# A change to a kernel

A Trainium2 kernel in Tile. Each change is traced through the code before it is run; then its result is given, and at the end why.

## The inputs

From the reference program:

~~~python
D_MODEL = 1024
BATCH = 1
SEQ = 1024
DEPTH = 2
BLOCK = 128
N_META = 16
PAD = BLOCK - N_META
EPS = 1e-6
HEAD_DIM = 64
SWA_HEADS = 8
SWA_KV_HEADS = 2
SWA_GROUP = SWA_HEADS // SWA_KV_HEADS
WINDOW = 128
SB_HEADS = 4
SB_SUB = 64
GLA_HEADS = 4
GLA_DK = 32
GLA_DV = 64
GLA_GATE_RANK = 16
GLA_TAU = 16.0
GLA_CHUNK = 16
SWA_WIDTH = SWA_HEADS * HEAD_DIM
SB_WIDTH = SB_HEADS * HEAD_DIM
GLA_WIDTH = GLA_HEADS * GLA_DV
MIX_WIDTH = SWA_WIDTH + SB_WIDTH + GLA_WIDTH
SWA_KV_WIDTH = SWA_KV_HEADS * HEAD_DIM
GLA_K_WIDTH = GLA_HEADS * GLA_DK
IN_COLS = (SWA_WIDTH + 2 * SWA_KV_WIDTH) + 3 * SB_WIDTH + (2 * GLA_K_WIDTH + GLA_WIDTH + GLA_GATE_RANK + GLA_WIDTH)
PEER_HEADS = 8
N_KEYS = 64
N_EXPERTS = N_KEYS * N_KEYS
PEER_DK = 256
PEER_HALF = PEER_DK // 2
PEER_TOPK = 16
kernel_name = "hymba_swa_stickbreak_gla_peer"
_drawn_inputs = setup_inputs
def setup_inputs(seed: int = 0) -> dict:
    key = jax.random.key(seed)
    ks = jax.random.split(key, 18)
    nrm = jax.random.normal
    f32 = jnp.float32
    return {
        "x": nrm(ks[0], (BATCH, SEQ, D_MODEL), f32),
        "meta_tokens": nrm(ks[1], (N_META, D_MODEL), f32),
        "attn_norm": 1.0 + 0.02 * nrm(ks[2], (DEPTH, D_MODEL), f32),
        "w_in": nrm(ks[3], (DEPTH, D_MODEL, IN_COLS), f32) * D_MODEL ** -0.5,
        "attn_sinks": 0.5 * nrm(ks[4], (DEPTH, SWA_HEADS), f32),
        "gla_gate_w2": nrm(ks[5], (DEPTH, GLA_GATE_RANK, GLA_K_WIDTH), f32) * GLA_GATE_RANK ** -0.5,
        "gla_gate_b": 0.1 * nrm(ks[6], (DEPTH, GLA_K_WIDTH), f32),
        "swa_out_norm": 1.0 + 0.02 * nrm(ks[7], (DEPTH, SWA_WIDTH), f32),
        "sb_out_norm": 1.0 + 0.02 * nrm(ks[8], (DEPTH, SB_WIDTH), f32),
        "gla_out_norm": 1.0 + 0.02 * nrm(ks[9], (DEPTH, GLA_WIDTH), f32),
        "w_out": nrm(ks[10], (DEPTH, MIX_WIDTH, D_MODEL), f32) * MIX_WIDTH ** -0.5,
        "ffn_norm": 1.0 + 0.02 * nrm(ks[11], (DEPTH, D_MODEL), f32),
        "peer_w_q": nrm(ks[12], (DEPTH, D_MODEL, PEER_HEADS * PEER_DK), f32) * D_MODEL ** -0.5,
        "peer_sub_keys": nrm(ks[13], (DEPTH, PEER_HEADS, 2, N_KEYS, PEER_HALF), f32) * PEER_HALF ** -0.5,
        "peer_u": nrm(ks[14], (DEPTH, N_EXPERTS, D_MODEL), f32) * D_MODEL ** -0.5,
        "peer_v": nrm(ks[15], (DEPTH, N_EXPERTS, D_MODEL), f32) * PEER_TOPK ** -0.5,
        "final_norm": 1.0 + 0.02 * nrm(ks[16], (D_MODEL,), f32),
    }
def setup_inputs(seed=0):
    import zlib
    import numpy as np
    out = dict(_drawn_inputs(seed))
    spreads = {}
    factors = {'attn_sinks': 64.0,
     'gla_gate_b': 2.862,
     'swa_out_norm': 9.594,
     'sb_out_norm': 11.098,
     'gla_out_norm': 18.236,
     'ffn_norm': 10.199,
     'final_norm': 23.303}
    for name, (base, spread) in spreads.items():
        noise = np.random.default_rng([zlib.crc32(name.encode()), seed]).standard_normal(out[name].shape)
        drawn = base * np.exp(spread * noise) if base else spread * noise
        out[name] = __import__('jax').numpy.asarray(drawn.astype(out[name].dtype))
    for name, factor in factors.items():
        out[name] = (out[name] * factor).astype(out[name].dtype)
    return out
~~~

## The kernel

This version passes the check below. Parts that the changes do not touch are left out, as marked.

~~~python
import contextlib
import itertools
import numpy as np
import concourse.bacc as _bacc
import concourse.bass as bass
import concourse.tile as tile
from concourse import mybir
from concourse._compat import with_exitstack
from concourse.bass_utils import run_bass_kernel_spmd as _run
from concourse.masks import make_identity
F32 = mybir.dt.float32
F32R = mybir.dt.float32r
F16 = mybir.dt.float16
BF16 = mybir.dt.bfloat16
U32 = mybir.dt.uint32
AF = mybir.ActivationFunctionType
ALU = mybir.AluOpType
AX = mybir.AxisListType
DEPTH = 2
BUD = 0.3
LAG = 1
EVERY = 24
HQ = 5
GLAG = 2
PR = 17
PEND = 29
QE = 31
WIDE = True
D = 1024
KT = 8
META = 16
T = 1024 + META
NEG = -1.0e30
EPS = 1e-6
GSC = float(2 ** 15)
STARTS = [0, 16, 24, 32, 40, 44, 48, 52] + list(range(56, 64))
# ... lines 37 to 39 left out
        self.meta = c0 < META
# ... lines 41 to 52 left out
def tile_trunk(ctx, tc, h0, w_pk, wgate, w2, glab, w_out, wqT, keysT, u_pk, v_w, sinks,
               n_attn, n_ffn, n_mix, n_fin, out):
    nc = tc.nc
    ACT, DVE, POOL, PE, SP = nc.scalar, nc.vector, nc.gpsimd, nc.tensor, nc.sync
    const = ctx.enter_context(tc.tile_pool(name="const", bufs=1))
    dram = ctx.enter_context(tc.tile_pool(name="scr", bufs=1, space=bass.MemoryType.DRAM))
    psum = ctx.enter_context(tc.tile_pool(name="ps", bufs=1, space=bass.MemoryType.PSUM))
    G_EL, HW = 32 * 528, KT * 272
    SPAN = [("qaT", 1088), ("qbT", 544), ("qcT", 272), ("kcT", 272), ("cum", 272), ("gr", 544), ("vc", 768), ("gl", 272)]
    place = {}
    NG = 10
    def lay(ar, plan, o, lim=None):
        for t, e, b in plan:
            e = (e + 7) // 8 * 8
            at = place.setdefault(t, [ar, [], 0])[1]
            while len(at) < b and (lim is None or o + e <= lim):
                at.append(o)
                o += e
        return o
    r0 = lay(0, [("whi", 1024, 2), ("wlo", 1024, 2), ("ah", 272, 4), ("al", 272, 4)], 0)
    HA, HB, HC = r0, r0 + HW, r0 - HW
    MIX = (r0 + 2 * HW, r0 + 3 * HW)
# ... lines 75 to 104 left out
    arenas = [const.tile([128, end_r], F32R, name="arena_r"), const.tile([128, max(end_p, end_a)], F32, name="arena")]
    wide = [("sel", 2), ("pc", 1), ("pp", 1), ("pmt", 1), ("osq", 1)]
    def widen():
        o = place["qaT0"][1][0]
        for t, n in wide:
            for i in range(n):
                place[t][1].append(o)
                o += 512
        assert o <= place["gl0"][1][0]
    def narrow():
        for t, n in wide:
            del place[t][1][-n:]
    def sb(shape, dt, tag, bufs=1):
        pl = place[tag]
        off = pl[1][pl[2] % len(pl[1])]
        pl[2] += 1
        n = 1
        for x in shape[1:]:
            n *= x
        words = (n * (2 if dt in (F16, BF16) else 4) + 3) // 4
        assert (dt == F32R) == (pl[0] == 0), tag
        a = arenas[pl[0]][0:shape[0], off:off + words]
        if dt not in (F32, F32R):
            a = a.bitcast(dt)
        a = a[:, 0:n]
        if len(shape) == 3:
            a = a.rearrange("p (a b) -> p a b", b=shape[2])
        elif len(shape) == 4:
            a = a.rearrange("p (a b c) -> p a b c", b=shape[2], c=shape[3])
        elif len(shape) == 5:
            a = a.rearrange("p (a b c d) -> p a b c d", b=shape[2], c=shape[3], d=shape[4])
        return a
    banks = [psum.tile([128, 512], F32, tag=f"b{i}", name=f"b{i}", bufs=1) for i in range(8)]
    rings = {}
    def set_rings(**kw):
        for tag, bs in kw.items():
            rings[tag] = [bs, 0]
    def ps1(tag="a"):
        r = rings[tag]
        r[1] += 1
        return banks[r[0][(r[1] - 1) % len(r[0])]]
    set_rings(d=(0, 1), o=(2,), a=(3, 4, 5, 6, 7), h=(0, 1, 6, 7), g=(2, 3), v=(4, 5, 6, 7, 2, 3))
    ident = const.tile([128, 128], F32, name="ident")
    make_identity(nc, ident)
    ident16 = const.tile([128, 128], F16, name="ident16")
    DVE.tensor_copy(ident16, ident)
    identb = const.tile([128, 128], BF16, name="identb")
    DVE.tensor_copy(identb, ident)
    ones = const.tile([128, 128], F32, name="ones")
    DVE.memset(ones, 1.0)
    zb = const.tile([128, 128], BF16, name="zb")
    DVE.memset(zb, 0.0)
    zf = const.tile([128, 1], F32, name="zf")
    DVE.memset(zf, 0.0)
    mc = const.tile([128, 128], F32, name="mc")
    POOL.affine_select(out=mc, in_=ones, pattern=[[1, 128]], compare_op=ALU.is_ge, fill=0.0, base=0,
                       channel_multiplier=-1)
    mp = const.tile([128, 128], F32, name="mp")
# ... lines 163 to 166 left out
    tri = const.tile([128, 128], U32, name="tri")
    DVE.tensor_copy(tri, trif)
    gm = const.tile([128, 16, 8], F32, name="gm")
# ... lines 170 to 174 left out
    blk2 = const.tile([128, 2], F32, name="blk2")
# ... lines 176 to 178 left out
    ind32 = const.tile([128, 32], F32, name="ind32")
# ... lines 180 to 185 left out
    rstA = const.tile([128, 272], F32, name="rstA")
    DVE.memset(rstA, 1.0)
    DVE.memset(rstA[:, 16:272].rearrange("p (b t) -> p b t", t=128)[:, :, 0:1], 0.0)
    mhalf = const.tile([128, 16], F32, name="mhalf")
    DVE.memset(mhalf, -0.5)
    g_attn = const.tile([128, DEPTH, KT], F32, name="g_attn")
    g_ffn = const.tile([128, DEPTH, KT], F32, name="g_ffn")
    g_mix = const.tile([128, DEPTH, KT], F32, name="g_mix")
    g_fin = const.tile([128, KT], F32, name="g_fin")
    sink_b = const.tile([128, DEPTH, 8], F32, name="sink_b")
    glab_sb = const.tile([128, DEPTH], F32, name="glab_sb")
    w2s = const.tile([32, DEPTH, 128], F32, name="w2s")
    def load_constants():
        SP.dma_start(w2s[0:16], w2.rearrange("l r c -> r l c"))
        SP.dma_start(w2s[16:32], w2.rearrange("l r c -> r l c"))
        SP.dma_start(glab_sb, glab)
        SP.dma_start(g_mix, n_mix)
        SP.dma_start(sink_b, sinks.rearrange("l h -> (l h)").unsqueeze(0).to_broadcast([128, 16]).rearrange(
            "p (l h) -> p l h", l=DEPTH))
        SP.dma_start(g_ffn, n_ffn)
        SP.dma_start(g_fin, n_fin)
    hv = [None] + [[dram.tile([128, T], F32, name=f"h{v}_{k}", tag=f"h{v}_{k}") for k in range(KT)]
# ... lines 208 to 210 left out
    def hload(ver, k, sp):
        ht = sb([128, 528], F32, "ht", 4)
        SP.dma_start(ht[:, 0:sp.w], hv[ver][k][:, sp.c0:sp.c1])
        return ht
    def hsq(ver, k, sp, ht):
        acc = sqs[ver][:, sp.c0:sp.c1]
        if k == 0:
            ACT.activation(acc, ht[:, 0:sp.w], AF.Square)
        else:
            sq = sb([128, 528], F32, "nsq", 2)
            ACT.activation(sq[:, 0:sp.w], ht[:, 0:sp.w], AF.Square)
            POOL.tensor_tensor(acc, acc, sq[:, 0:sp.w], op=ALU.add)
    def hupdate(ver, k, sp, ht, ps):
        w = sp.w
        DVE.tensor_tensor(ht[:, 0:w], ht[:, 0:w], ps, op=ALU.add)
        SP.dma_start(hv[ver][k][:, sp.c0:sp.c1], ht[:, 0:w])
        hsq(ver, k, sp, ht)
    QSPL = (POOL,)
    lo_eng = {"seq": [POOL], "i": 0}
    def split_on(*engines):
        lo_eng["seq"] = engines
    def split(src, hi, lo):
        ACT.activation(hi, src, AF.Copy)
        eng = lo_eng["seq"][lo_eng["i"] % len(lo_eng["seq"])]
        lo_eng["i"] += 1
        n = src.shape[1]
        parts = [(eng, 0, n)] if not isinstance(eng, tuple) else [(e, i * n // 2, (i + 1) * n // 2)
                                                                  for i, e in enumerate(eng)]
        for e, a, b in parts:
            e.tensor_tensor(lo[:, a:b], src[:, a:b], hi[:, a:b].bitcast(F32), op=ALU.subtract)
    def wload(src, n=1024):
        raw = sb([128, n], F32, "wraw", 4)
        SP.dma_start(raw, src)
        return raw
    def wtile(src, n=1024):
        raw = wload(src, n)
        n = raw.shape[1]
        hi = sb([128, n], F32R, "whi", 3)
        lo = sb([128, n], F32R, "wlo", 3)
        split(raw, hi, lo)
        return hi, lo
    class Rows:
        def __init__(self, halves):
            self.halves = halves
        def at(self, lo, k, o, w):
            c = self.halves[k // 4] + lo * (HW // 2) + k % 4 * 272 + o
            return arenas[0][:, c:c + w]
        def several(self, lo, k0, nk):
            c = self.halves[k0 // 4] + lo * (HW // 2) + k0 % 4 * 272
            return arenas[0][:, c:c + nk * 272].rearrange("p (k t) -> p k t", t=272)
    def dense(wsrc, x, sp, xo=0):
        wh, wl = wtile(wsrc)
        ps = ps1("d")[:, 0:sp.w]
        for k in range(KT):
            ks = slice(k * 128, (k + 1) * 128)
            for i, (wt, low) in enumerate(((wh, 0), (wh, 1), (wl, 0))):
                PE.matmul(ps, wt[:, ks], x.at(low, k, xo, sp.w), start=(k == 0 and i == 0),
                          stop=(k == KT - 1 and i == 2))
        return ps
    def rstd(ver, sp, sqk=None):
# ... lines 271 to 285 left out
        for a, b, m in grp:
            DVE.tensor_scalar(ms[0:m, a:b], ss[0:m, a:b], 1.0 / D, EPS, op0=ALU.mult, op1=ALU.add)
            POOL.tensor_tensor(rs[0:m, a:b], ms[0:m, a:b], mhalf[0:m, a:b], op=ALU.pow)
        ps = ps1("d")
# ... lines 290 to 296 left out
    def apply(ver, sp, g, x, rb, ks=range(KT), src=None):
        w = sp.w
        for k in ks:
            xt = sb([128, 528], F32, "ht")
            if src is None:
                SP.dma_start(xt[:, 0:w], hv[ver][k][:, sp.c0:sp.c1])
            DVE.scalar_tensor_tensor(xt[:, 0:w], xt[:, 0:w] if src is None else src[:, k], g[:, k:k + 1], rb[:, 0:w],
                                     op0=ALU.mult, op1=ALU.mult)
            xh = x.at(0, k, 0, w)
            ACT.activation(xh, xt[:, 0:w], AF.Copy)
            DVE.tensor_tensor(x.at(1, k, 0, w), xt[:, 0:w], xh.bitcast(F32), op=ALU.subtract)
    m_scr = [[dram.tile([128, KT * 128], F32, name=f"m{l}_{i}", tag=f"m{l}_{i}") for i in range(8)]
             for l in range(DEPTH)]
    def make_m(l, lo, hi):
        for i in range(lo, hi):
            wq = [wload(wqT[l, 2 * i + e]) for e in range(2)]
            kt = sb([128, 2, 64], F32, "kt", 2)
            SP.dma_start(kt, keysT[l][:, 2 * i:2 * i + 2, :])
            for half in range(2):
                ps = ps1("d")
# ... lines 317 to 325 left out
                ACT.activation(mk, tp, AF.Copy)
                SP.dma_start(m_scr[l][i][:, half * 512:half * 512 + 512], mk)
    class Layer:
        pass
    def slot(n):
        return (n + 2) % 6
    def attn_layer(l):
        L = Layer()
        L.kaT = sb([128, 768], F32, "kaT")
        L.kbT = sb([128, 2, T], F32, "kbT")
        L.va = sb([128, 6, 128], F32, "va")
        L.vb = sb([128, 9, 256], F32, "vb")
        L.S = sb([128, 256], F32, "S")
        L.last = l == DEPTH - 1
        return L
    def evac(dst, pss, sp, **kw):
        ACT.activation(dst[:, 0:sp.w], pss, AF.Copy, scale=kw.get("scale", 1.0))
    def proj_span(l, L, sp, x):
        A = Layer()
        w = sp.w
        A.sp = sp
        A.mo = mo = META if sp.meta else 0
        A.b0 = b0 = (sp.c0 + mo - META) // 128
        def proj(g):
            return dense(w_pk[l, g], x, sp)
# ... lines 351 to 372 left out
        A.qaT = sb([128, 4, 272], F32, "qaT" + pr)
        A.qbT = sb([128, 2, 272], F32, "qbT" + pr)
        A.qcT = sb([128, 272], F32, "qcT" + pr)
        A.kcT = sb([128, 272], F32, "kcT" + pr)
        A.cum = cum = sb([128, 272], F32, "cum" + pr)
        A.gr = sb([128, 2, 272], F32, "gr" + pr)
        A.vc = sb([128, 3, 256], F32, "vc" + pr)
        for i in range(2):
            evac(L.kbT[:, i, sp.c0:sp.c1], proj(i), sp)
        for i in range(2):
            evac(A.qbT[:, i], proj(2 + i), sp, scale=0.125)
        for i in range(2):
            vtrans(4 + i, L.vb, 128 * i, b0 + 1, False)
        yield A
        if sp.meta:
            POOL.memset(L.kaT[:, slot(-1) * 128:slot(-1) * 128 + 112], 0.0)
        evac(L.kaT[:, slot(b0) * 128 - mo:slot(b0) * 128 - mo + w], proj(6), sp)
        vtrans(7, L.va, 0, slot(b0), True)
        for i in range(4):
            evac(A.qaT[:, i], proj(8 + i), sp, scale=0.125)
        evac(A.kcT, proj(12), sp)
        evac(A.qcT, proj(13), sp, scale=32.0 ** -0.5)
        graw = sb([128, KT, 16], F32, "graw")
        SP.dma_start(graw, wgate[l])
        ghl = sb([128, KT, 32], F32R, "ghl")
        ACT.activation(ghl[:, :, 0:16], graw, AF.Copy)
# ... lines 399 to 403 left out
        A.gl = sb([32, 272], F32, "gl" + pr)
# ... lines 405 to 407 left out
        for i in range(2):
            pss = proj(16 + i)
            evac(A.gr[:, i], pss, sp)
        yield A
    def gla_gate(l, A):
        w = A.sp.w
        ps = ps1()
        PE.matmul(ps[:, 0:w], w2s[:, l, :], A.gl[:, 0:w], start=True, stop=True)
        A.la = la = sb([128, 272], F32, "la")
        A.lb = lb = sb([128, 272], F32, "lb")
        ACT.activation(la[:, 0:w], ps[:, 0:w], AF.Abs, bias=glab_sb[:, l:l + 1])
        ACT.activation(la[:, 0:w], la[:, 0:w], AF.Tanh, scale=0.5)
        DVE.tensor_scalar(lb[:, 0:w], ps[:, 0:w], glab_sb[:, l:l + 1], 0.0, op0=ALU.add, op1=ALU.min)
    def gla_setup(l, L, A):
        sp, mo, w, cum = A.sp, A.mo, A.sp.w, A.cum
        lb, la = A.lb, A.la
        DVE.tensor_tensor(lb[:, 0:w], lb[:, 0:w], la[:, 0:w], op=ALU.add)
        DVE.tensor_tensor_scan(cum[:, 0:w], rstA[:, 16 - mo:16 - mo + w], lb[:, 0:w], 0.0, op0=ALU.mult, op1=ALU.add)
        c4 = cum[:, mo:mo + 256]
        q4 = A.qcT[:, mo:mo + 256]
        k4 = A.kcT[:, mo:mo + 256]
        A.fac = fac = sb([128, 8, 128], F32, "fac")
        A.fl8 = sb([128, 2, 256], F32, "fl8")
        POOL.memset(A.fl8, 0.0)
        def lev(a, Lw):
            return a.rearrange("p (g a l) -> p g a l", a=2, l=Lw)
        def facv(i, Lw):
            return fac[:, i, :].rearrange("p (g l) -> p g l", l=Lw)
        for li, Lw in enumerate((64, 32, 16, 8)):
            cv = lev(c4, Lw)
            ref = cv[:, :, 0, Lw - 1:Lw].to_broadcast([128, 128 // Lw, Lw])
            DVE.tensor_tensor(facv(2 * li, Lw), ref, cv[:, :, 0, :], op=ALU.subtract)
            DVE.tensor_tensor(facv(2 * li + 1, Lw), cv[:, :, 1, :], ref, op=ALU.subtract)
        ACT.activation(fac, fac, AF.Exp, scale=1.0 / 16.0)
        for li, Lw in enumerate((64, 32, 16)):
            DVE.tensor_tensor(facv(2 * li, Lw), facv(2 * li, Lw), lev(k4, Lw)[:, :, 0, :], op=ALU.mult)
            DVE.tensor_tensor(facv(2 * li + 1, Lw), facv(2 * li + 1, Lw), lev(q4, Lw)[:, :, 1, :], op=ALU.mult)
        DVE.tensor_tensor(facv(7, 8), facv(7, 8), lev(q4, 8)[:, :, 1, :], op=ALU.mult)
        for e in range(2):
            DVE.tensor_tensor(lev(A.fl8[:, e], 8)[:, e::2, 0, :], facv(6, 8)[:, e::2], lev(k4, 8)[:, e::2, 0, :],
                              op=ALU.mult)
        A.qin = qin = sb([128, 256], F32, "qin", 2)
        ACT.activation(qin, c4, AF.Exp, scale=1.0 / 16.0)
        DVE.tensor_tensor(qin, qin, q4, op=ALU.mult)
        A.kin = kin = sb([128, 272], F32, "kin", 2)
        cb = c4.rearrange("p (b t) -> p b t", t=128)
        DVE.tensor_tensor(kin[:, mo:mo + 256].rearrange("p (b t) -> p b t", t=128),
                          cb[:, :, 127:128].to_broadcast([128, 2, 128]), cb, op=ALU.subtract)
        if sp.meta:
            DVE.tensor_tensor(kin[:, 0:16], cum[:, 15:16].to_broadcast([128, 16]), cum[:, 0:16], op=ALU.subtract)
        ACT.activation(kin[:, 0:w], kin[:, 0:w], AF.Exp, scale=1.0 / 16.0)
        DVE.tensor_tensor(kin[:, 0:w], kin[:, 0:w], A.kcT[:, 0:w], op=ALU.mult)
        A.dt = sb([128, 2], F32, "dt", 2)
        ACT.activation(A.dt.unsqueeze(2), cb[:, :, 127:128], AF.Exp, scale=1.0 / 16.0)
        if sp.meta and not L.last:
            A.vmeta = sb([16, 128], F32, "vmeta")
            SP.dma_start(A.vmeta, L.va[112:128, slot(-1), :])
        A.mix = Rows(MIX)
    def tq_of(A, n):
        return 0 if n < 0 else A.mo + (n - A.b0) * 128
    def post(l, A, src, k0, nk, b0, nb, m, t0, gate=False, scale=1.0, eps=None):
        w = nb * nk * m
        sq = sb([128, 512], F32, "osq")
        mt = sb([128, 512], F32, "pmt")
        ACT.activation(mt[:, 0:w], src, AF.Copy, scale=scale)
        ACT.activation(sq[:, 0:w], src, AF.Square, scale=scale)
        n = nb * nk
        ss = ps1()
        for j in range(n):
            PE.matmul(ss[0:m, 2 * j:2 * j + 2], sq[:, j * m:(j + 1) * m], blk2, start=True, stop=True)
        ms = sb([128, 8], F32, "oms")[0:m, 0:2 * n]
        if eps is None:
            DVE.tensor_scalar(ms, ss[0:m, 0:2 * n], 1.0 / 64, EPS, op0=ALU.mult, op1=ALU.add)
        else:
            DVE.scalar_tensor_tensor(ms, ss[0:m, 0:2 * n], 1.0 / 64, eps, op0=ALU.mult, op1=ALU.add)
        POOL.tensor_tensor(ms, ms, mhalf[0:m, 0:2 * n], op=ALU.pow)
        rs = ps1()
        for j in range(n):
            for e in range(2):
                PE.matmul(rs[64 * e:64 * e + 64, j * m:(j + 1) * m],
                          ms[:, 2 * j + e:2 * j + e + 1].to_broadcast([m, 64]), ident[0:m, 0:m], start=True, stop=True)
        def v4(a):
            return a[:, 0:w].rearrange("p (b k q) -> p b k q", k=nk, q=m)
        if gate:
            DVE.tensor_tensor(mt[:, 0:w], mt[:, 0:w], rs[:, 0:w], op=ALU.mult)
            DVE.tensor_tensor(v4(mt)[:, 0], v4(mt)[:, 0], A.gr[:, :, t0:t0 + m], op=ALU.mult)
        else:
            for k in range(nk):
                DVE.scalar_tensor_tensor(v4(mt)[:, :, k], v4(mt)[:, :, k], g_mix[:, l, k0 + k:k0 + k + 1],
                                         v4(rs)[:, :, k], op0=ALU.mult, op1=ALU.mult)
        def dst(lo):
            return A.mix.several(lo, k0, nk)[:, :, t0:t0 + nb * m].rearrange("p k (b q) -> p b k q", q=m)
        ACT.activation(dst(0), v4(mt), AF.Copy)
        A.done = DVE.tensor_tensor(dst(1), v4(mt), dst(0).bitcast(F32), op=ALU.subtract).ins
    def swa(l, L, A, n):
        meta = n < 0
        m = META if meta else 128
        tq = tq_of(A, n)
        prev, cur = slot(n - 1), slot(n)
        ks = [(0, slot(-1) * 128 + 112, 16)] if meta else [(0, prev * 128, 256)] if cur == prev + 1 else [
            (0, prev * 128, 128), (128, cur * 128, 128)]
        svs = []
        eps = sb([128, 8], F32, "eps")[0:m]
        for kh in range(2):
# ... lines 512 to 544 left out
            ACT.activation(es_, es_, AF.Exp)
            DVE.tensor_tensor(den, den, es_, op=ALU.add)
            DVE.scalar_tensor_tensor(eps[:, 4 * kh:4 * kh + 4], den, EPS, den, op0=ALU.mult, op1=ALU.mult)
            svs.append(sv)
            yield
        oT = None
        for kh, sv in enumerate(svs):
# ... lines 552 to 554 left out
            tv = tp.rearrange("p (i q) -> p i q", i=4)
            if oT is None:
                oT = ps1()
            ov = oT[:, 0:4 * m].rearrange("p (k q) -> p k q", k=4)[:, 2 * kh:2 * kh + 2]
            vh = slice(kh * 64, kh * 64 + 64)
            pc = sb([128, 4, 128], F32, "pc")
            if meta:
                ACT.activation(pc[0:16, :, 0:16], tv[0:16, :, 0:16], AF.Copy)
                for e in range(2):
                    PE.matmul(ov[64 * e:64 * e + 64], A.vmeta[0:16, vh], pc[0:16, e::2, 0:16], start=True, stop=True)
            else:
                pp = sb([128, 4, 128], F32, "pp")
                DVE.tensor_tensor(pp, tv, mp.unsqueeze(1).to_broadcast([128, 4, 128]), op=ALU.mult)
                DVE.tensor_tensor(pc, tv, mc.unsqueeze(1).to_broadcast([128, 4, 128]), op=ALU.mult)
                for e in range(2):
                    PE.matmul(ov[64 * e:64 * e + 64], L.va[:, prev, vh], pp[:, e::2, :], start=True, stop=False)
                for e in range(2):
                    PE.matmul(ov[64 * e:64 * e + 64], L.va[:, cur, vh], pc[:, e::2, :], start=False, stop=True)
        post(l, A, oT[:, 0:4 * m], 0, 4, 0, 1, m, tq, eps=eps)
    def sbreak(l, L, A, n, oT):
        meta = n < 0
        m = META if meta else 128
# ... lines 577 to 589 left out
        for p in range(2):
            carry = [None, None]
            om = None
            for ci in range(nch):
# ... lines 594 to 597 left out
                for e in range(2):
                    pb = slice(64 * e, 64 * e + 64)
                    z = ps1()
                    PE.matmul(z[0:m, 0:wd], A.qbT[pb, p, tq:tq + m], L.kbT[pb, p, lo:hi], start=True, stop=not has_d)
                    if has_d:
                        PE.matmul(z[0:m, d0 - lo:wd], identb[0:m, 0:m], negT[0:m, 0:m], start=False, stop=True)
                    keep = sb([128, 24 if meta else 514], F32, "keep" + mt)
                    beta = sb([128, 16 if meta else 512], F32, "beta" + mt)
                    ACT.activation(beta[0:m, 0:wd], z[0:m, 0:wd], AF.Tanh, scale=0.5)
                    ACT.activation(keep[0:m, 0:wd], beta[0:m, 0:wd], AF.Copy, bias=0.5, scale=-0.5)
                    if carry[e] is None:
                        POOL.memset(keep[0:m, wd:wd + 1], 1.0)
                    else:
                        POOL.tensor_copy(keep[0:m, wd:wd + 1], carry[e])
                    DVE.tensor_tensor_scan(keep[0:m, 0:wd][:, ::-1], keep[0:m, 0:wd][:, ::-1],
                                           zf[0:m, 0:1].to_broadcast([m, wd]), keep[0:m, wd:wd + 1],
                                           op0=ALU.mult, op1=ALU.add)
                    DVE.scalar_tensor_tensor(beta[0:m, 0:wd], beta[0:m, 0:wd], 1.0, keep[0:m, 1:wd + 1],
                                             op0=ALU.add, op1=ALU.mult)
                    if lo > 0:
                        cr = sb([128, 1], F32, "carry")
# ... lines 619 to 625 left out
                while o < hi:
                    bl.append((o - lo, 128, (o - META) // 128 + 1))
                    o += 128
                yield
                aTs = []
                s0 = 1 if lo == 0 else 0
# ... lines 632 to 636 left out
                    tv = tp.rearrange("p (b q) -> p b q", b=4)
                    if s0:
                        DVE.tensor_copy(aT[0:16, 0, 0:m], tv[0:16, 0, 0:m])
                    if len(bl) > s0:
                        if e:
                            ACT.activation(aT[:, s0:len(bl), :], tv[:, s0:len(bl), :], AF.Copy)
                        else:
                            DVE.tensor_copy(aT[:, s0:len(bl), :], tv[:, s0:len(bl), :])
                    aTs.append(aT)
                if meta:
                    om = ps1()
                    ov = om[:, 0:16]
                else:
                    ov = oT[:, (n - A.b0) * 256 + p * 128:(n - A.b0) * 256 + p * 128 + 128]
                for j, (o, kw, vi) in enumerate(bl):
                    for e in range(2):
                        h = 2 * p + e
                        PE.matmul(ov[64 * e:64 * e + 64, :], L.vb[0:kw, vi, h * 64:h * 64 + 64], aTs[e][0:kw, j, 0:m],
                                  start=meta, stop=meta)
                if meta:
                    DVE.tensor_copy(A.osm[:, p, :], ov)
                yield
    def gla(l, L, A, n, outp=True):
        meta = n < 0
        m = META if meta else 128
        bi = 0 if meta else n - A.b0
        t0 = tq_of(A, n)
        B = 16 if meta else 8
        nch = m // B
        vi = 0 if meta else bi + 1
        if outp:
            cc = A.cum[:, t0:t0 + m].rearrange("p (c s) -> p c s", s=B)
            qq = A.qcT[:, t0:t0 + m].rearrange("p (c s) -> p c s", s=B)
            dp = ps1()
            for e in range(B // 8):
                E = sb([128, 1024], F32, "E")
                Ev = E[:, 0:8 * m].rearrange("p (t c s) -> p t c s", t=8, s=B)
                shp = [128, 8, nch, B]
                c8 = cc[:, :, 8 * e:8 * e + 8].rearrange("p c t -> p t c").unsqueeze(3).to_broadcast(shp)
                q8 = qq[:, :, 8 * e:8 * e + 8].rearrange("p c t -> p t c").unsqueeze(3).to_broadcast(shp)
                POOL.tensor_tensor(Ev, c8, cc.unsqueeze(1).to_broadcast(shp), op=ALU.subtract)
                ACT.activation(Ev, Ev, AF.Exp, scale=1.0 / 16.0)
                Em = Ev.rearrange("p t c s -> p t (c s)")
                DVE.scalar_tensor_tensor(Em, Em, 1.0, A.kcT[:, t0:t0 + m].unsqueeze(1).to_broadcast([128, 8, m]),
                                         op0=ALU.min, op1=ALU.mult)
                DVE.tensor_tensor(Ev, Ev, q8, op=ALU.mult)
                yield
                for j in range(4):
                    PE.matmul(dp[32 * j:32 * j + 32, 2 * e * m:2 * e * m + 2 * m], ind32, Em[:, j::4, :],
                              start=True, stop=True)
            nt = B // 4
            dT = sb([128, 512], F32, "Am")
            ACT.activation(dT[:, 0:nt * m], dp[:, 0:nt * m], AF.Copy)
            if not meta:
                facq = sb([128, 4, 4, 64], F32, "E")
                POOL.tensor_tensor(facq, A.fac[:, 1:8:2, bi * 64:bi * 64 + 64].unsqueeze(1).to_broadcast(
                    [128, 4, 4, 64]), ind.unsqueeze(2).unsqueeze(3).to_broadcast([128, 4, 4, 64]), op=ALU.mult)
            dd = ps1()
            for g in range(nt):
                PE.transpose(dd[0:m, g * 128:g * 128 + 128], dT[:, g * m:g * m + m], ident)
            if not meta:
                rp = ps1()
                id4 = identb.unsqueeze(1).to_broadcast([128, 4, 128])
                PE.matmul(rp, zb, id4, start=True, stop=False)
                rv = rp.rearrange("p (h t) -> p h t", h=4)
                rect = []
                for li, Lw in enumerate((64, 32, 16)):
                    for g in range(64 // Lw):
                        fo = bi * 64 + g * Lw
                        r0, c0 = 2 * Lw * g, 2 * Lw * g + Lw
                        rect.append((r0, Lw, c0, Lw, A.fac[:, 2 * li, fo:fo + Lw], facq[:, :, li, g * Lw:(g + 1) * Lw]))
                for g in range(8):
                    fo = bi * 128 + g // 2 * 32
                    rect.append((g // 2 * 32, 32, 16 * g + 8, 8, A.fl8[:, g % 2, fo:fo + 32],
                                 facq[:, :, 3, g * 8:g * 8 + 8]))
                rect.sort(key=lambda r: -r[1] * 1000 + r[0] % 64 // 32)
                for r0, rw, c0, cw, lt, rt in rect:
                    PE.matmul(rv[r0:r0 + rw, :, c0:c0 + cw], lt, rt, start=False, stop=False)
                PE.matmul(rp, zb, id4, start=False, stop=True)
            Am = sb([128, 4, 128], F32, "Am")
            Av = Am[0:m, :, 0:m].rearrange("p h (c t) -> p h c t", t=B)
            msk = mc[0:16, 0:16].unsqueeze(1) if meta else gm
            DVE.tensor_tensor(Av, msk.unsqueeze(1).to_broadcast([m, 4, nch, B]),
                              dd[0:m, 0:nt * 128].rearrange("p (t x) -> p x t", x=32)[:, 0:4, :].unsqueeze(2)
                              .to_broadcast([m, 4, nch, B]), op=ALU.mult)
            if not meta:
                DVE.tensor_tensor(Am, Am, rv, op=ALU.add)
            op = ps1()
            ov = op[:, 0:2 * m].rearrange("p (k q) -> p k q", k=2)
            for p in range(2):
                if not meta:
                    PE.matmul(ov[:, p, :], L.S[:, p * 128:p * 128 + 128], A.qin[:, bi * 128:bi * 128 + 128],
                              start=True, stop=False)
                for e in range(2):
                    h = 2 * p + e
                    PE.matmul(ov[64 * e:64 * e + 64, p, :], A.vc[0:m, vi, h * 64:h * 64 + 64], Am[0:m, h, 0:m],
                              start=meta, stop=True)
            post(l, A, op[:, 0:2 * m], 6, 2, bi, 1, m, t0, gate=True)
        tp = ps1()
        PE.transpose(tp[0:m, 0:128], A.kin[:, t0:t0 + m], ident)
        ki = sb([128, 128], F32, "ki")
        ACT.activation(ki[0:m], tp[0:m, 0:128], AF.Copy)
        kvp = ps1()
        PE.matmul(kvp[:, 0:256], ki[0:m, :], A.vc[0:m, vi, :], start=True, stop=True)
        km = sb([128, 256], F32, "km") if not meta else L.S
        DVE.tensor_tensor(km.rearrange("p (h v) -> p h v", h=4), kvp[:, 0:256].rearrange("p (h v) -> p h v", h=4),
                          ind.unsqueeze(2).to_broadcast([128, 4, 64]), op=ALU.mult)
        if not meta:
            DVE.scalar_tensor_tensor(L.S, L.S, A.dt[:, bi:bi + 1], km, op0=ALU.mult, op1=ALU.add)
    def braided(*gens):
        gens = list(gens)
        while gens:
            for g in list(gens):
                if next(g, gens) is gens:
                    gens.remove(g)
                else:
                    yield
    def turns(*gens):
        for g in gens:
            yield from g
    def braid(*gens):
        for _ in braided(*gens):
            pass
    def attn_span(l, L, A):
        w = A.sp.w
        blist = [A.b0, A.b0 + 1]
        meta = A.sp.meta and not L.last
        id4 = identb.unsqueeze(1).to_broadcast([128, 4, 128])
        for i in range(2):
            sg = sb([128, 272], F32, "osq")
            ACT.activation(sg[:, 0:w], A.gr[:, i, 0:w], AF.Tanh, scale=0.5)
            DVE.tensor_scalar(sg[:, 0:w], sg[:, 0:w], 0.5, 0.5, op0=ALU.mult, op1=ALU.add)
            DVE.scalar_tensor_tensor(A.gr[:, i, 0:w], sg[:, 0:w], g_mix[:, l, 6 + i:7 + i], A.gr[:, i, 0:w],
                                     op0=ALU.mult, op1=ALU.mult)
        gla_gate(l, A)
        DVE.tensor_scalar(A.la[:, 0:w], A.la[:, 0:w], 0.5, 0.5, op0=ALU.mult, op1=ALU.add)
        ACT.activation(A.la[:, 0:w], A.la[:, 0:w], AF.Ln)
        gla_setup(l, L, A)
        if A.sp.meta:
            if meta:
                A.osm = sb([128, 2, 16], F32, "osm")
                braid(sbreak(l, L, A, -1, None), swa(l, L, A, -1))
                post(l, A, A.osm.rearrange("p k q -> p (k q)"), 4, 2, 0, 1, META, 0, scale=0.5)
            braid(gla(l, L, A, -1, meta))
        def stick():
            oT = ps1("o")
            PE.matmul(oT, zb, id4, start=True, stop=False)
            yield from braided(*[sbreak(l, L, A, n, oT) for n in blist])
            PE.matmul(oT, zb, id4, start=False, stop=True)
            post(l, A, oT, 4, 2, 0, 2, 128, A.mo, scale=0.5)
        W = turns(*[swa(l, L, A, n) for n in blist])
        H = turns(*[gla(l, L, A, n) for n in blist])
        S = stick()
        braid(S, S, H, W)
    def out_span(l, L, A):
        sp = Span(META, A.sp.c1) if (A.sp.meta and L.last) else A.sp
        for j in range(KT):
            ht = hload(2 * l, j, sp)
            ps = dense(w_out[l, j], A.mix, sp, sp.c0 - A.sp.c0)
            hupdate(2 * l + 1, j, sp, ht, ps)
    def ramp(shape, tag, parts):
        a = sb(shape, F16, tag)
        for o, n, base, step in parts:
            POOL.iota(a[:, o:o + n], pattern=[[step, n], [0, shape[2]]], base=base, channel_multiplier=0,
                      allow_small_or_imprecise_dtypes=True)
        return a
    yall = arenas[0][:, r0:r0 + 4 * HW].rearrange("p (s x) -> p s x", s=2)
    def peer_setup(qa, qb):
        P = Layer()
        P.sp = sp = Span(qa.c0, qb.c1)
        P.parts = [(0, qa), (qa.w, qb)]
        P.merge = qa.w == qb.w
        P.mS = sb([128, 5, 128], F16, "mS")
        P.rS = sb([128, 5, 128], F16, "rS")
        P.gS = sb([128, 5, 128], F32, "gS")
        P.s = [None] * 4
        P.ns = 4 if len(sp.tiles) == 4 else 3
        P.mT = sb([128, 528], F16, "mT")
        P.rT = sb([128, 528], F16, "rT")
        P.gh = sb([128, 528], F16, "gh")
        P.gl = sb([128, 528], F16, "glo")
        P.rows = P.gated = 0
        P.wide = False
        return P
    def yv(half, lo, k, o, w):
        c = k // 4 * HW + lo * (HW // 2) + k % 4 * 272 + o
        return yall[:, :, c:c + w] if half is None else yall[:, half, c:c + w]
    def scores(l, P, c, halves, ring):
        sp = P.sp
        his, los = [], []
        for kh in range(2):
            raw = sb([128, 1024], F32, "wraw")
            for i in range(2):
                SP.dma_start(raw[:, i * 512:(i + 1) * 512], m_scr[l][2 * c + i][:, kh * 512:(kh + 1) * 512])
            hi = sb([128, 1024], F32R, "whi")
            lo = sb([128, 1024], F32R, "wlo")
# ... lines 833 to 835 left out
        nt = len(sp.tiles)
        if P.s[c] is None:
            P.s[c] = sb([128, P.ns, nt, 4, 64], F32, "s")[:, c % P.ns]
            if sp.meta:
                POOL.memset(P.s[c][:, 0], 0.0)
        for j, (o, m) in enumerate(sp.tiles):
            half = 1 if o >= P.parts[1][0] else 0
            if half not in halves:
                continue
            oo = o - P.parts[half][0]
# ... lines 846 to 852 left out
    def route(*args):
        for _ in route_steps(*args):
            pass
    def route_steps(P, c, startT, pidxT):
        nt = len(P.sp.tiles)
        ng = 2 * nt
        def top16(s, val, idx):
            DVE.max(val[:, 0:8], s)
            DVE.max_index(idx[:, 0:8], val[:, 0:8], s)
            DVE.match_replace(s, val[:, 0:8], s, -3.0e38)
            DVE.max(val[:, 8:16], s)
            DVE.max_index(idx[:, 8:16], val[:, 8:16], s)
        V = sb([128, 5, 4, 16], F32, "V")
        I = sb([128, 5, 4, 16], U32, "I")
        for j in range(nt):
            for a in range(4):
                top16(P.s[c][:, j, a, :], V[:, j, a], I[:, j, a])
                yield 0.7
        Vg = V[:, 0:nt].rearrange("p j (h q) n -> p (j h) q n", q=2)
        Ig = I[:, 0:nt].rearrange("p j (h q) n -> p (j h) q n", q=2)
        C = sb([128, NG, 64], F32, "C")[:, 0:ng]
        DVE.tensor_tensor(C[:, :, 0:16], Vg[:, :, 0, 0:1].to_broadcast([128, ng, 16]), Vg[:, :, 1, 0:16], op=ALU.add)
        DVE.tensor_tensor(C[:, :, 16:40].rearrange("p g (a b) -> p g a b", b=8),
                          Vg[:, :, 0, 1:4].unsqueeze(3).to_broadcast([128, ng, 3, 8]),
                          Vg[:, :, 1, 0:8].unsqueeze(2).to_broadcast([128, ng, 3, 8]), op=ALU.add)
        DVE.tensor_tensor(C[:, :, 40:56].rearrange("p g (a b) -> p g a b", b=4),
                          Vg[:, :, 0, 4:8].unsqueeze(3).to_broadcast([128, ng, 4, 4]),
                          Vg[:, :, 1, 0:4].unsqueeze(2).to_broadcast([128, ng, 4, 4]), op=ALU.add)
        DVE.tensor_tensor(C[:, :, 56:64], Vg[:, :, 0, 8:16], Vg[:, :, 1, 0:1].to_broadcast([128, ng, 8]), op=ALU.add)
        yield 1.1
        W = sb([128, NG, 16], F32, "W")[:, 0:ng]
        J = sb([128, NG, 16], U32, "J")[:, 0:ng]
        for g in range(ng):
            top16(C[:, g, :], W[:, g], J[:, g])
            yield 0.7
        gsl = P.gS[:, 0:nt, 32 * c:32 * c + 32]
        mx = sb([128, NG], F32, "rmx")[:, 0:ng]
        DVE.tensor_copy(mx, W[:, :, 0])
        DVE.tensor_tensor(W, W, mx.unsqueeze(2).to_broadcast([128, ng, 16]), op=ALU.subtract)
        ACT.activation(W, W, AF.Exp)
        sr = sb([128, NG], F32, "rsr")[:, 0:ng]
        DVE.tensor_reduce(sr, W, axis=AX.X, op=ALU.add)
        DVE.reciprocal(sr, sr)
        DVE.tensor_tensor(gsl.rearrange("p j (h s) -> p j h s", s=16), W.rearrange("p (j h) s -> p j h s", h=2),
                          sr.rearrange("p (j h) -> p j h", h=2).unsqueeze(3).to_broadcast([128, nt, 2, 16]),
                          op=ALU.mult)
        yield 1.3
        def t16(tag):
            return sb([128, 16, NG], F16, tag)[:, :, 0:ng]
        def sw(a):
            return a.rearrange("p s g -> p g s")
# ... lines 904 to 907 left out
        DVE.tensor_scalar(tb, cf, 40.0, -4.0, op0=ALU.is_ge, op1=ALU.mult)
        DVE.scalar_tensor_tensor(ta, ta, 15.0, tb, op0=ALU.add, op1=ALU.add)
        DVE.tensor_scalar(tb, cf, 56.0, -3.0, op0=ALU.is_ge, op1=ALU.mult)
        DVE.tensor_tensor(ta, ta, tb, op=ALU.add)
        DVE.tensor_copy(qi, sw(ta))
        DVE.tensor_tensor(qi, qi, J, op=ALU.bitwise_and)
# ... lines 914 to 918 left out
        sh = [128, 16, 16, ng]
        yield 2.0
        for idx, table, cmp, cst, dst in ((cf, dl, ALU.is_ge, startT, fi), (qf, i1, ALU.is_equal, pidxT, tb)):
            X = sb([128, 16, 16, NG], F16, "X")[:, :, :, 0:ng]
            DVE.tensor_tensor(X, idx.unsqueeze(2).to_broadcast(sh), cst[:, :, 0:ng].unsqueeze(1).to_broadcast(sh),
                              op=cmp)
            yield 1.4
            DVE.tensor_tensor(X, X, table.unsqueeze(1).to_broadcast(sh), op=ALU.mult)
            yield 1.4
            n = 8
            while n > 1:
                DVE.tensor_tensor(X[:, :, 0:n, :], X[:, :, 0:n, :], X[:, :, n:2 * n, :], op=ALU.add)
                n //= 2
            DVE.tensor_tensor(dst, X[:, :, 0, :], X[:, :, 1, :], op=ALU.add)
            yield 1.4
        fj = tb
        DVE.tensor_scalar(ta, fj, 32.0, None, op0=ALU.is_ge)
        dm = P.mS[:, 0:nt, 32 * c:32 * c + 32].rearrange("p j (h s) -> p s j h", s=16)
        dr = P.rS[:, 0:nt, 32 * c:32 * c + 32].rearrange("p j (h s) -> p s j h", s=16)
        DVE.scalar_tensor_tensor(fi, fi, 2.0, ta, op0=ALU.mult, op1=ALU.add)
        DVE.tensor_copy(dm, fi.rearrange("p s (j h) -> p s j h", h=2))
        DVE.scalar_tensor_tensor(ta, ta, -32.0, fj, op0=ALU.mult, op1=ALU.add)
        DVE.tensor_copy(dr, ta.rearrange("p s (j h) -> p s j h", h=2))
    def after(ins):
        return contextlib.nullcontext() if ins is None else tc.issue_after(ins)
    def cuts(P, halves):
        if len(halves) == 2 and P.merge:
            return [(None, 0, P.sp.w)]
        return [(h, P.parts[h][0], P.parts[h][1].w) for h in halves]
    def hidden(l, P, G, lo, hi, ring, cst=None, end=32, behind=()):
        cs = cuts(P, (0, 1))
        behind = list(behind)
        for r in range(lo, hi):
            wh, wl = wtile(u_pk[l, r])
            pss = [ps1(ring)[:, 0:w] for h, o, w in cs]
            for k in range(KT):
                ks = slice(k * 128, (k + 1) * 128)
                for i, (wt, low) in enumerate(((wh, 0), (wh, 1), (wl, 0))):
                    with after(behind[-1 - GLAG] if k + i == 0 and len(behind) > GLAG else None):
                        for ps, (h, o, w) in zip(pss, cs):
                            PE.matmul(ps, wt[:, ks], yv(h, low, k, 0, w // 2 if h is None else w),
                                      start=(k == 0 and i == 0), stop=(k == KT - 1 and i == 2))
            for ps, (h, o, w) in zip(pss, cs):
                n = min(max(P.gated - o, 0), w)
# ... lines 963 to 969 left out
            done = None
            while cst and P.gated < P.sp.w and P.gated * (end - lo) < P.sp.w * (r + 1 - lo):
                done = gates(P, G, *cst)
            if cst:
                behind.append(done)
    def slots(P):
        sp = P.sp
        for j, (o, m) in enumerate(sp.tiles):
# ... lines 978 to 982 left out
            tg = ps1("g")
            last = PE.transpose(tg[:, 0:m], P.gS[0:m, j, :], ident[0:m, 0:m])
            ACT.activation(P.gh[:, o:o + m], tg[:, 0:m], AF.Copy, scale=GSC)
            DVE.scalar_tensor_tensor(P.gl[:, o:o + m], tg[:, 0:m], GSC, P.gh[:, o:o + m], op0=ALU.mult,
                                     op1=ALU.subtract)
        return last.ins
    def gates(P, G, iotaM, iotaR):
        t0 = P.gated
        def v4(a, n):
            return a[:, t0:t0 + 16].rearrange("p (b t) -> p b t", t=4).unsqueeze(2).to_broadcast([128, 4, n, 4])
        Lh = sb([128, 4, 128, 4], F16, "L", 2)
        DVE.tensor_tensor(Lh, iotaM.unsqueeze(1).to_broadcast([128, 4, 128, 4]), v4(P.mT, 128), op=ALU.is_equal)
        R = sb([128, 3, 4, 32, 4], F16, "R", 2)
# ... lines 996 to 1004 left out
        if P.wide:
            for u in range(2):
                ps = ps1("g")
                for i in range(8 * u, 8 * u + 8):
                    b, t = i // 4, i % 4
                    last = PE.matmul(ps[:, i % 8 * 64:i % 8 * 64 + 64].rearrange("p (a r) -> p a r", a=2), Lh[:, b, :, t],
                              R[:, 1:3, b, :, t], start=True, stop=True)
                pv = ps.rearrange("p (t a r) -> p a r t", a=2, r=32)
# ... lines 1013 to 1030 left out
    def values(*args, **kw):
        for _ in values_steps(*args, **kw):
            pass
# ... lines 1034 to 1063 left out
    negT = const.tile([128, 128], BF16, name="negT")
# ... lines 1065 to 1070 left out
    def first(q):
        for k in range(KT):
            hsq(0, k, quarters[q], hload(0, k, quarters[q]))
    XR = [Rows((HA, HB)), Rows((HC, HA)), Rows((HB, HC)), Rows((HA, HB))]
    Y = [XR[0], Rows(MIX)]
# ... lines 1076 to 1087 left out
    L = attn_layer(0)
# ... lines 1089 to 1092 left out
    A = next(pr)
# ... lines 1094 to 1097 left out
    for l in range(DEPTH):
# ... lines 1099 to 1101 left out
        P = peer_setup(qs[0], qs[1])
        for q in range(4):
# ... lines 1104 to 1125 left out
            if q < 3:
                A = nA
# ... lines 1128 to 1132 left out
        G = sb([128, 32, 528], F32, "G")
# ... lines 1134 to 1149 left out
        Q = peer_setup(qs[2], qs[3])
# ... lines 1151 to 1185 left out
        if more:
            values(l, Q, G, (0, 1), 0, 4)
            L = attn_layer(l + 1)
            pr = proj_span(l + 1, L, quarters[0], XR[0])
            A = next(pr)
# ... lines 1191 to 1201 left out
        for sp in qs[0:2]:
# ... lines 1203 to 1209 left out
        for half, (o, sp) in enumerate(Q.parts):
# ... lines 1211 to 1221 left out
def _layout(x, meta_tokens, attn_norm, w_in, attn_sinks, gla_gate_w2, gla_gate_b, swa_out_norm, sb_out_norm,
            gla_out_norm, w_out, ffn_norm, peer_w_q, peer_sub_keys, peer_u, peer_v, final_norm):
    A = np.ascontiguousarray
# ... lines 1225 to 1240 left out
    def pk(g):
        return np.asarray(g).reshape(DEPTH, KT, 128).transpose(2, 0, 1)
    mix = np.concatenate([np.asarray(swa_out_norm), np.asarray(sb_out_norm), np.asarray(gla_out_norm)], axis=1)
# ... lines 1244 to 1248 left out
def kernel(**inputs):
# ... lines 1250 to 1253 left out
    for name, a in arrays:
        aps.append(nc.dram_tensor(f"in_{name}_dram", a.shape, mybir.dt.from_np(a.dtype), kind="ExternalInput").ap())
        feeds[f"in_{name}_dram"] = a
    out = nc.dram_tensor("out_0_dram", (KT, 128, 1024), F32, kind="ExternalOutput").ap()
# ... lines 1258 to 1263 left out
~~~

## The check

Each version is built for the chip and then run in the instruction-level simulator with its race detector on. The run must end, and the outputs must be finite and agree with the reference within bounds. A version can fail by a data race, a semaphore race, a deadlock, NaN or inf, wrong values, a read of memory that it has not written, or a refusal by the build. The simulator fills memory that was never written with NaN and refuses most reads of bytes that still belong to an earlier tile. Tile gives a tile its slot at its first write; tiles of one tag take their slots in the order in which the code first writes them, while other ready work may be reordered; a deadlock over slots is found when the kernel is built.

## Change 1, to the kernel above

~~~diff
--- before.py
+++ after.py
@@ -438,6 +438,7 @@
             ref = cv[:, :, 0, Lw - 1:Lw].to_broadcast([128, 128 // Lw, Lw])
             DVE.tensor_tensor(facv(2 * li, Lw), ref, cv[:, :, 0, :], op=ALU.subtract)
             DVE.tensor_tensor(facv(2 * li + 1, Lw), cv[:, :, 1, :], ref, op=ALU.subtract)
+        yield
         ACT.activation(fac, fac, AF.Exp, scale=1.0 / 16.0)
         for li, Lw in enumerate((64, 32, 16)):
             DVE.tensor_tensor(facv(2 * li, Lw), facv(2 * li, Lw), lev(k4, Lw)[:, :, 0, :], op=ALU.mult)
@@ -446,6 +447,7 @@
         for e in range(2):
             DVE.tensor_tensor(lev(A.fl8[:, e], 8)[:, e::2, 0, :], facv(6, 8)[:, e::2], lev(k4, 8)[:, e::2, 0, :],
                               op=ALU.mult)
+        yield
         A.qin = qin = sb([128, 256], F32, "qin", 2)
         ACT.activation(qin, c4, AF.Exp, scale=1.0 / 16.0)
         DVE.tensor_tensor(qin, qin, q4, op=ALU.mult)
@@ -459,10 +461,6 @@
         DVE.tensor_tensor(kin[:, 0:w], kin[:, 0:w], A.kcT[:, 0:w], op=ALU.mult)
         A.dt = sb([128, 2], F32, "dt", 2)
         ACT.activation(A.dt.unsqueeze(2), cb[:, :, 127:128], AF.Exp, scale=1.0 / 16.0)
-        if sp.meta and not L.last:
-            A.vmeta = sb([16, 128], F32, "vmeta")
-            SP.dma_start(A.vmeta, L.va[112:128, slot(-1), :])
-        A.mix = Rows(MIX)
     def tq_of(A, n):
         return 0 if n < 0 else A.mo + (n - A.b0) * 128
     def post(l, A, src, k0, nk, b0, nb, m, t0, gate=False, scale=1.0, eps=None):
@@ -762,32 +760,41 @@
         blist = [A.b0, A.b0 + 1]
         meta = A.sp.meta and not L.last
         id4 = identb.unsqueeze(1).to_broadcast([128, 4, 128])
-        for i in range(2):
-            sg = sb([128, 272], F32, "osq")
-            ACT.activation(sg[:, 0:w], A.gr[:, i, 0:w], AF.Tanh, scale=0.5)
-            DVE.tensor_scalar(sg[:, 0:w], sg[:, 0:w], 0.5, 0.5, op0=ALU.mult, op1=ALU.add)
-            DVE.scalar_tensor_tensor(A.gr[:, i, 0:w], sg[:, 0:w], g_mix[:, l, 6 + i:7 + i], A.gr[:, i, 0:w],
-                                     op0=ALU.mult, op1=ALU.mult)
-        gla_gate(l, A)
-        DVE.tensor_scalar(A.la[:, 0:w], A.la[:, 0:w], 0.5, 0.5, op0=ALU.mult, op1=ALU.add)
-        ACT.activation(A.la[:, 0:w], A.la[:, 0:w], AF.Ln)
-        gla_setup(l, L, A)
-        if A.sp.meta:
+        A.mix = Rows(MIX)
+        if meta:
+            A.osm = sb([128, 2, 16], F32, "osm")
+            A.vmeta = sb([16, 128], F32, "vmeta")
+            SP.dma_start(A.vmeta, L.va[112:128, slot(-1), :])
+        def stick():
             if meta:
-                A.osm = sb([128, 2, 16], F32, "osm")
-                braid(sbreak(l, L, A, -1, None), swa(l, L, A, -1))
+                yield from sbreak(l, L, A, -1, None)
                 post(l, A, A.osm.rearrange("p k q -> p (k q)"), 4, 2, 0, 1, META, 0, scale=0.5)
-            braid(gla(l, L, A, -1, meta))
-        def stick():
             oT = ps1("o")
             PE.matmul(oT, zb, id4, start=True, stop=False)
             yield from braided(*[sbreak(l, L, A, n, oT) for n in blist])
             PE.matmul(oT, zb, id4, start=False, stop=True)
             post(l, A, oT, 4, 2, 0, 2, 128, A.mo, scale=0.5)
-        W = turns(*[swa(l, L, A, n) for n in blist])
-        H = turns(*[gla(l, L, A, n) for n in blist])
-        S = stick()
-        braid(S, S, H, W)
+        def window():
+            for n in [-1] * meta + blist:
+                yield from swa(l, L, A, n)
+        def linear():
+            gla_gate(l, A)
+            DVE.tensor_scalar(A.la[:, 0:w], A.la[:, 0:w], 0.5, 0.5, op0=ALU.mult, op1=ALU.add)
+            ACT.activation(A.la[:, 0:w], A.la[:, 0:w], AF.Ln)
+            pass
+            yield from gla_setup(l, L, A)
+            for i in range(2):
+                sg = sb([128, 272], F32, "osq")
+                ACT.activation(sg[:, 0:w], A.gr[:, i, 0:w], AF.Tanh, scale=0.5)
+                DVE.tensor_scalar(sg[:, 0:w], sg[:, 0:w], 0.5, 0.5, op0=ALU.mult, op1=ALU.add)
+                DVE.scalar_tensor_tensor(A.gr[:, i, 0:w], sg[:, 0:w], g_mix[:, l, 6 + i:7 + i], A.gr[:, i, 0:w],
+                                         op0=ALU.mult, op1=ALU.mult)
+            pass
+            if A.sp.meta:
+                yield from gla(l, L, A, -1, meta)
+            for n in blist:
+                yield from gla(l, L, A, n)
+        braid(stick(), linear(), window())
     def out_span(l, L, A):
         sp = Span(META, A.sp.c1) if (A.sp.meta and L.last) else A.sp
         for j in range(KT):
~~~

### Trace

1. The diff, hunk by hunk.
 - `gla_setup` gains two `yield`s and becomes a generator. It touches tags `fac`, `fl8`, `qin`, `kin`, `dt`.
 - Its tail loses the `vmeta` load and `A.mix = Rows(MIX)`.
 - `attn_span` now sets `A.mix`, allocates `osm` and loads `vmeta` first.
 - `stick()` absorbs the meta `sbreak` and its `post`.
 - `window()` chains `swa` over `[-1] * meta + blist`.
 - `linear()` holds gate, setup, the `osq` gating loop, the meta `gla` and the two block `gla`s.
 - `braid(S, S, H, W)` becomes `braid(stick(), linear(), window())`. All three streams draw PSUM banks from ring `a`, banks 3 to 7.

2. Generator conversion. Is `gla_setup` ever called without being driven? The only printed call is `yield from gla_setup(l, L, A)`. Its `fac`, `fl8`, `qin`, `kin`, `dt` are read by `gla`, which runs later in the same `linear()`. `A.la` and `A.lb` are read before the first yield. Closed for the printed call.

3. The moved `vmeta` load. Who writes `L.va[112:128, slot(-1), :]`? slot(-1) = 1, and `vtrans(7, L.va, 0, slot(b0), True)` sits in `proj_span` before its last `yield A`; the body of `vtrans` is left out. The load is still traced before `swa(-1)` reads `A.vmeta[0:16, vh]`. `L.last` is covered because `meta = A.sp.meta and not L.last`. `-1` in `[-1] * meta` needs a bool or int; `c0 < META` gives a bool. Closed.

4. `osm`: `stick` writes both p halves via `DVE.tensor_copy(A.osm[:, p, :], ov)` and only then runs `post`. `A.mix` is assigned before any `post`. The posts write rows k 0-3, 4-5 and 6-7, so the streams do not overlap. Closed.

5. Scratch tags. Is `osq` for `sg` clobbered across a yield? The loop has no yield, and `post` has none, so each use ends inside one step. `eps` is held across yields but only by `window`, which runs its `swa`s in turn. `fac`, `E`, `Am`, `ki`, `km` belong to `linear` alone. `keep` and `beta` belong to `stick`, with names varied by `mt`. The arena offsets are left out, so aliasing between tags cannot be judged. Nothing fails here on the printed lines.

6. PSUM banks held across yields. `ps1` hands out `r[0][(r[1] - 1) % len(r[0])]`, with printed `a=(3, 4, 5, 6, 7)`, so every fifth request returns the same bank. Nothing checks that the holder is done.
 - `sbreak`: `z` is consumed before its yield; `om` is taken, written and copied between yields; `oT` is ring `o`, bank 2.
 - `swa`: the printed `oT` and `post` banks have no yield in between. The first part is left out.
 - `gla`: `dp = ps1()` comes before `for e in range(B // 8)`, and the loop body has a `yield` before its matmuls.

7. Is `dp` live across a yield? For a block, B = 8, so there is one trip: yield, matmuls, then `ACT.activation(dT[:, 0:nt * m], dp[:, 0:nt * m], AF.Copy)`. Nothing is stored in `dp` before the yield. For meta, B = 16 and there are two trips. Trip e = 0 writes columns 0:32 (2·m = 32), then the e = 1 trip yields, then columns 32:64 are written and `dT` reads 0:64. So columns 0:32 are live across one yield. Formerly `braid(gla(l, L, A, -1, meta))` ran alone and no other stream could draw a bank then. Now two others can.

8. Rounds of the braid, order stick, linear, window, layer 0, quarter 0 (`meta` true).
 - Linear: step 1 ends at setup's first yield, step 2 at its second, step 3 takes `dp` and yields at e = 0, step 4 writes columns 0:32 and yields at e = 1, step 5 writes 32:64 and reads.
 - Stick: step 1 is p = 0, two `z`. Step 2 is transposes and `om`. Step 3 is p = 1, two `z`. Step 4 is transposes and `om`. Step 5 leaves `sbreak(-1)`, runs `post` (`ss`, `rs`: 2 banks), takes `o`, and runs block b0's first `sbreak` trip (two `z`): 4 requests.
 - This takes the meta `sbreak` as one chunk, which its 16 keys suggest; `nch` itself is left out.
 - Window: step 1 is kh = 0, step 2 kh = 1, step 3 finishes `swa(-1)` and runs kh = 0 of block 0, step 4 is kh = 1 of block 0.

9. Requests between linear's step 4 and step 5: window step 4, then stick step 5. Let x be the banks one kh takes for its scores; those lines are left out, but 4 heads by 256 keys of fp32 are 1024 columns, and a bank holds 512, so two banks if all are kept (the Trainium skill: one matmul output fits one bank). The total is x + 4. With x ≥ 1 from ring `a` that is at least 5 consecutive requests on a ring of 5, so one is certain to be `dp`'s bank, whatever the phase.

10. With x = 2 and `dp` as request 0: window step 3 draws two `tp`, `oT`, `ss`, `rs` and two scores, 1 to 7, counting one `tp` per kh. Stick step 4 draws 8 to 10, and 10 is `dp`'s bank, used before linear's step 4 writes, so harmless. Window step 4 draws 11 and 12. Stick step 5 draws `ss` 13, `rs` 14, `z` 15. Request 15 is `dp`'s bank again. `PE.matmul(z[0:m, 0:wd], ...)` with m = 128 and start=True overwrites columns from 0 on all partitions. Columns 0:32 of `dp` then hold stick-breaking logits.

11. Could this surface as a race instead? Each bank is one tile, and Tile derives the order of its accesses from the traced order: e = 0 write, `z` write, `z` read, e = 1 write, `dT` read. All are ordered, so the loss is deterministic. The bytes were written by finite products, so no unwritten read and no NaN follows. The e = 1 write uses start=True, which clears the bits but not the data (the Trainium skill, PSUM rules), so columns 0:32 keep the logits.

12. Does it reach the output? `dT` is transposed into `dd`, masked by `mc` into `Am`, multiplied by `A.vc`, and goes through `post` into mix rows 6-7 for the 16 meta positions. Half of the `t` rows of the diagonal tile are wrong. `post` normalises, so the size of the logits does not matter, but the directions do. `gla_out_norm` carries a factor of 18.236. `out_span` adds the result to the meta columns of h, and layer 1 uses them as keys, values and the initial `L.S` for the real tokens.

13. Weighing: steps 2 to 5 close or stay open only on unseen layout. Step 9 gives a fault met on every schedule, unless left-out lines set a larger ring `a` or draw the scores elsewhere. The forecast is finite, deterministic wrong values, from `dp` held over the e = 1 yield in the meta `gla`.

Verdict before the run: it gives wrong values (chance of passing: 12 in 100).

### Result

The version produced NaN or inf.

~~~text
NonfiniteError: dt.float32@b3_68_set:[[512, 128], [1, 32]]_acted has 256 nonfinite elements, 6.25%
~~~

## Trying a fix

Steps 7 to 10 found it: `b3` is the meta `post`'s `op[:, 0:32]`. Masked logits in `dp` columns 16:32 spoil only t = 4: 4 heads by 64 rows, 256 elements; near 1e30, likely from `NEG`, they overflow `AF.Square`. Both trips need one uninterrupted bank.

~~~diff
--- before.py
+++ after.py
@@ -666,5 +666,4 @@
             cc = A.cum[:, t0:t0 + m].rearrange("p (c s) -> p c s", s=B)
             qq = A.qcT[:, t0:t0 + m].rearrange("p (c s) -> p c s", s=B)
-            dp = ps1()
             for e in range(B // 8):
                 E = sb([128, 1024], F32, "E")
@@ -679,5 +678,7 @@
                                          op0=ALU.min, op1=ALU.mult)
                 DVE.tensor_tensor(Ev, Ev, q8, op=ALU.mult)
-                yield
+                if e == 0:
+                    yield
+                    dp = ps1()
                 for j in range(4):
                     PE.matmul(dp[32 * j:32 * j + 32, 2 * e * m:2 * e * m + 2 * m], ind32, Em[:, j::4, :],
~~~

The bank of `dp` is now drawn after the only yield of the loop, and both trips' matmuls and the copy into `dT` follow in one step, with no other `ps1` request between them. No tile or space is added, and the three streams stay braided. The remaining risk is a second fault hidden behind this one, in scratch offsets on left-out lines that the new braid makes live together. That is less likely than a pass. Chance of passing: 83 in 100.

The patched version passed the check.

The run confirms that keeping both trips in one step removes the nonfinite values; it does not show what `negT` holds or where `d0` places it, which left-out lines set (no chip run). The patch cures the fault and gives up the `yield` between the meta trips. On the printed lines, copying each trip's columns of `dp` into `dT` before that `yield` should also do; it was not run. The count fits a causal `negT` placed from column 16: columns 16:32 carry t = 4 to 7 on successive groups of 32 partitions, and there the mask reaches only the queries of the first group. The other seven of t = 0 to 7 get unmasked logits, wrong but finite.

## Why change 1 failed

The rule comes from the code: `ps1` recycles a bank without asking its holder, so a bank with live sums may cross a `yield` only if the draws made before its last read do not come round to it; on this ring the fifth does. Before the change the meta `gla` was braided alone, and a block's single trip stores nothing in `dp` before its `yield`. A chip would lose the same sums, since the overwrite is in the program itself (not run).

The trace in hindsight. Steps 6 to 9 found the real place, and step 10 the likely intruder; the forecast broke in steps 10 to 12, and the "finite" that step 13 drew from them is false. Step 10 quoted the `z` matmul and called the bytes "stick-breaking logits". It skipped the very next matmul into the same bank, `PE.matmul(z[0:m, d0 - lo:wd], identb[0:m, 0:m], negT[0:m, 0:m], start=False, stop=True)`.

Step 11 concluded that finite products bring no NaN, without asking how large they are or whether a later product could overflow. Step 12 said that `post` normalises so size does not matter, but `post` squares first. The lines that fill `negT` are left out, but `NEG = -1.0e30` is printed among the constants, and its square, 1e60, is beyond fp32.

Step 12's "Half of the `t` rows" is right for wrong values, but only one of those rows overflows. The patched version takes the bank after the `yield`, so steps 7 to 9 were enough to place the repair, though not to name the outcome.

To carry over. When a change lets other streams draw from a PSUM ring while a bank is held across a yield, count the draws up to its last read. If they come round to it, list everything the next holder writes there, masks of -1e30 included, and follow those magnitudes through every later operation, squares above all, before choosing between wrong values and inf.
